# A change to a kernel

A Trainium2 kernel in raw Bass. Each change is traced through the code before it is run; then its result is given, and at the end why.

## The inputs

From the reference program:

~~~python
D_MODEL = 1024
BATCH = 1
SEQ = 256
DEPTH = 2
N_MIXERS = 2
N_SUBLAYERS = 3
ATTN_HEADS = 8
ATTN_HEAD_DIM = D_MODEL // (2 * ATTN_HEADS)
ATTN_V_DIM = 2 * ATTN_HEAD_DIM
Q_BLOCK = 128
NUM_BUCKETS = 32
MAX_DISTANCE = 128
HGRN_EXPAND = 128
HGRN_HEADS = D_MODEL // HGRN_EXPAND
HGRN_FORGET_DIM = HGRN_HEADS * HGRN_EXPAND
HGRN_HEAD_V = D_MODEL // HGRN_HEADS
HGRN_CHUNK = 64
D_FF = 2816
N_ATTN_LAYERS = (DEPTH + 1) // 2
N_HGRN_LAYERS = DEPTH // 2
EPS = 1e-6
N_ATTN_LAYERS_2 = (DEPTH + 1) // 2
N_CONV_LAYERS = DEPTH // 2
RMS_EPS = 1e-6
HEAD_DIM = 64
N_Q_HEADS = D_MODEL // HEAD_DIM
N_KV_HEADS = 4
GROUP = N_Q_HEADS // N_KV_HEADS
WINDOW = 128
ROT_DIM = HEAD_DIM // 4
ROPE_THETA = 500000.0
QKV_DIM = (N_Q_HEADS + 2 * N_KV_HEADS) * HEAD_DIM
NEG_INF = -1e30
CONV_WIDTH = 3
PEER_HEADS = 8
N_KEYS = 128
N_EXPERTS = N_KEYS * N_KEYS
PEER_TOPK = 16
QUERY_DIM = 256
QUERY_HALF = QUERY_DIM // 2
TOKEN_BLOCK = 128
_drawn_inputs = setup_inputs
def setup_inputs(seed=0):
    out = dict(first_inputs(seed))
    for name, value in second_inputs(seed + 1).items():
        if name != "x":
            out[name + "_2"] = value
    return out
def setup_inputs(seed=0):
    import zlib
    import numpy as np
    out = dict(_drawn_inputs(seed))
    spreads = {}
    factors = {'norm_g': 3.098,
     'attn_q_gain': 8.0,
     'attn_k_gain': 8.0,
     'attn_subln_gain': 5.699,
     'hgrn_out_gain': 8.0,
     'norm_ffn_2': 19.325,
     'attn_q_norm_2': 4.54,
     'attn_k_norm_2': 3.767,
     'attn_sinks_2': 34.984}
    for name, (base, spread) in spreads.items():
        noise = np.random.default_rng([zlib.crc32(name.encode()), seed]).standard_normal(out[name].shape)
        drawn = base * np.exp(spread * noise) if base else spread * noise
        out[name] = jnp.asarray(drawn.astype(out[name].dtype))
    for name, factor in factors.items():
        out[name] = (out[name] * factor).astype(out[name].dtype)
    return out
~~~

## The kernel

This version passes the check below. Parts that the changes do not touch are left out, as marked.

~~~python
import itertools
import math
from contextlib import ExitStack
import concourse.bass as bass
import numpy as np
from concourse import mybir
from concourse.alu_op_type import AluOpType as ALU
ACT = mybir.ActivationFunctionType
F32, F32R = mybir.dt.float32, mybir.dt.float32r
U32 = mybir.dt.uint32
BF16 = mybir.dt.bfloat16
F16 = mybir.dt.float16
AX = mybir.AxisListType
P = 128
T = 256
# ... lines 16 to 22 left out
CHUNK = 16
SLOTS = 4
NORMS = 10
HEADS = 8
EXP_J = 64
# ... lines 28 to 33 left out
COPIES = P // FEW
FEW_STEPS = HEADS * TOPK // COPIES
# ... lines 36 to 42 stand in the diff
MOD_PLAN = {("ffn_in", 0): (1, 0, 11), ("ffn_down", 0): (1, 0, 7), ("attn", 0): (2, 0, 3), ("ffn_in", 1): (1, 0, 11),
            ("ffn_down", 1): (1, 0, 7), ("ffn_in", 2): (1, 0, 11), ("ffn_down", 2): (1, 0, 7), ("ffn_in", 3): (1, 2, 4)}
RAW_PAIRS = 2
def raw_pairs(ph):
    return ph.pairs if ph.kind in ("swa", "query", "conv") else RAW_PAIRS
# ... lines 48 to 76 left out
class Phase:
    def __init__(self, kind, pair0, pairs, tiles, evac0, evacs, index, rp0=0):
        self.kind, self.pair0, self.pairs, self.tiles = kind, pair0, pairs, tiles
        self.evac0, self.evacs, self.index, self.rp0 = evac0, evacs, index, rp0
    def part(self, a, n):
        return Phase(self.kind, self.pair0 + a, n, self.tiles, self.evac0, self.evacs, self.index, a)
def stream_plan():
    ffn = lambda q: [("ffn_in", 11, CHUNK, 22, q), ("ffn_down", 8, KF // 2, 0, q)]
    rows = ffn(0) + [("attn", 6, CHUNK, 8, 0), ("out", 2, CHUNK, 0, 0)] + ffn(1) + ffn(2)
    rows += [("hgrn", 8, CHUNK, 12, 0), ("out", 2, CHUNK, 0, 1)] + ffn(3)
    rows += [("swa", 3, CHUNK, 6, 0), ("out", 2, CHUNK, 0, 2)]
    peer = lambda l: [("query", 4, CHUNK, 8, l)] + [(kind, HALF_CHUNKS // 2, CHUNK, 0, 2 * l + g)
                                                    for kind in ("expert_u", "expert_v") for g in range(P // EXP_J)]
    rows += peer(0) + [("conv", 6, CHUNK, 12, 0), ("out", 2, CHUNK, 0, 3)] + peer(1)
    plan, pair, evac = {}, 0, 1
    for kind, pairs, tiles, evacs, index in rows:
        plan[(kind, index)] = Phase(kind, pair, pairs, tiles, evac, evacs, index)
        pair += pairs
# ... lines 95 to 103 left out
def mods_by(plan, kind, index):
    return modulation_plan(plan)[(kind, index)][2] + 2 * MOD_PLAN[(kind, index)][2]
def pairs_of(eng, ph):
    first, end, rp0 = ph.pair0, ph.pair0 + ph.pairs, ph.rp0
    at = first
# ... lines 109 to 120 left out
def opened(eng, ph):
    first, n = MOD_PLAN.get((ph.kind, ph.index), (0, 0, ph.pairs))[1:]
    begin = 1 if (ph.kind, ph.index) == ("ffn_in", 0) else raw_pairs(ph)
    few = first + n
    cuts = [0, begin, few, ph.pairs] if ph.kind == "ffn_in" and few < ph.pairs else [0, begin, ph.pairs]
# ... lines 126 to 137 stand in the diff
    adds = lambda c: min(FEW_STEPS, max(c - DOTS - 2, 0))
    return range(FEW_STEPS + adds(m), FEW_STEPS + adds(m + 1))
def beyond_plan(ph, rp):
    first, n = MOD_PLAN[(ph.kind, ph.index)][1:]
    return not first <= rp < first + n if isinstance(rp, int) else ph.kind == "ffn_in" and first + n < ph.pairs
def each_pair(ph):
    for rp in range(ph.pairs):
        pair = ph.pair0 + rp
        yield ph.rp0 + rp, pair, pair % 2, pair // 2
def build(nc, x, cols, const, pick, lvmask, rel, bucket, c_row, ada, ffn_in, ffn_down, attn, out_w, hgrn, swa, conv,
# ... lines 148 to 150 left out
    phase_at = {ph.pair0: ph for ph in plan.values()}
# ... lines 152 to 156 left out
    with ExitStack() as ctx:
# ... lines 158 to 167 left out
        raw = at("raw", [P, SLOTS, CHUNK * P], F32, 0)
        w_lo = at("w_lo", [P, SLOTS, CHUNK * P], F32R, 0)
        w_hi = at("w_hi", [P, SLOTS, CHUNK * P], F32R, 32 * KB)
# ... lines 171 to 229 left out
        M = 184 * KB
# ... lines 231 to 263 left out
        route = at("route", [P, 3, T], F32, M + 20 * KB)
# ... lines 265 to 309 left out
        mz = psum("mz", [P, 4, 512])
# ... lines 311 to 318 left out
        hi_ready, lo_ready = sem("hi_ready"), sem("lo_ready")
# ... lines 320 to 351 left out
        best_d, best_e, rt_src, rt_mm, rt_cp = sem("best_d"), sem("best_e"), sem("rt_src"), sem("rt_mm"), sem("rt_cp")
# ... lines 353 to 362 left out
        few_in, lo_shared = sem("few_in"), sem("lo_shared")
# ... lines 364 to 384 left out
        def _(sp):
# ... lines 386 to 389 left out
            def first_weights(j):
                sp.dma_start(raw[:, j, 0:CHUNK * P], ffn_in[0][j]).then_inc(landed[j], 16)
# ... lines 392 to 401 left out
            sp.dma_start(raw[:, 2, 0:CHUNK * P], ffn_in[0][2]).then_inc(landed[2], 16)
            for s in range(MOD_STEPS - 2, MOD_STEPS):
                first_mods_in(s)
            sp.dma_start(raw[:, 3, 0:CHUNK * P], ffn_in[0][3]).then_inc(landed[3], 16)
# ... lines 406 to 408 left out
            def weights(ph, after=None):
                n = ph.tiles * P
                for rp, pair, half, lap in pairs_of(sp, ph):
                    for j in range(2):
# ... lines 413 to 415 left out
                        src = source[ph.kind][ph.index]
                        sp.dma_start(raw[:, 2 * half + j, 0:n], src[bass.ds(2 * rp + j, 1)]).then_inc(landed[2 * half + j], 16)
                    if after:
                        after(rp, half)
            def spill(l, rp):
# ... lines 421 to 427 stand in the diff
            def fetch(rp):
# ... lines 429 to 432 left out
            for ph in plan.values():
                l = ph.index // 2
                if ph.kind == "expert_u" and ph.index % 2:
                    for rp in range(ph.pairs):
# ... lines 437 to 439 left out
                elif ph.kind == "expert_v" and ph.index % 2 == 0:
                    for rp in range(2):
                        weights(ph.part(rp, 1))
                        spill(l, ph.pairs - 2 + rp)
# ... lines 444 to 450 left out
                elif ph.kind == "expert_v":
                    for rp in range(ph.pairs):
                        weights(ph.part(rp, 1))
                        if RING - 1 <= rp < ph.pairs - 1:
                            sp.wait_ge(ws_lo, HALF_CHUNKS * (2 * l + 1) + 2 * (rp + 1 - RING) + 2)
                            fetch(rp + 1)
                elif ph.pair0 == 0:
                    sp.wait_ge(bias_row, 1)
                    sp.dma_start(bias_dram, bias_sb[:]).then_inc(bias_out, 16)
                    weights(ph.part(2, ph.pairs - 2))
                elif ph.kind == "swa":
                    weights(ph.part(0, 1))
                    sp.dma_start(pick_sb[:], pick).then_inc(pick_in, 16)
                    weights(ph.part(1, ph.pairs - 1))
# ... lines 465 to 472 left out
        def _(pe):
# ... lines 474 to 494 left out
            def tile_product(outp, slot, tile0, rhs, k0, kn, last_k, wait_k=None):
                for k in range(kn):
# ... lines 497 to 499 left out
                    mm(outp, w_hi[:, slot, a:a + P], rhs[:, k0 + k].rearrange("p a t -> p (a t)"),
                       start=(k0 + k == 0), stop=False, skip_group_check=True)
                    last = mm(outp[:, 0:T], w_lo[:, slot, a:a + P], rhs[:, k0 + k, 0, :],
                              start=False, stop=(k0 + k == last_k), skip_group_check=True)
                return last
            def raw_part(n, outp, slot, tile0, k):
# ... lines 506 to 512 left out
            def raw_pair(ph, n):
                pair, half = ph.pair0, ph.pair0 % 2
                x0 = KD * (n - 1)
                def part(j, t, k):
                    return raw_part(n, pp[:, j, t], 2 * half + j, t * KD, k)
# ... lines 518 to 576 left out
                pe.wait_ge(lo_ready, 2 * pair + 2)
# ... lines 578 to 591 left out
            def first_pair(ph, n):
                pair, half = ph.pair0, ph.pair0 % 2
                def part(j, t, k):
                    return tile_product(pp[:, j, t], 2 * half + j, t * KD + k, hs, k, 1, KD - 1)
                pe.wait_ge(evac_done, ph.evac0)
                for j in range(2):
                    pe.wait_ge(lo_ready, 2 * pair + j + 1)
# ... lines 599 to 614 left out
            def products(ph, n):
# ... lines 616 to 620 left out
                raw = raw_pairs(ph) if n else 1
                for rp, pair, half, lap in each_pair(ph.part(1, raw - 1)):
                    for j in range(2):
                        pe.wait_ge(lo_ready, 2 * pair + j + 1)
# ... lines 625 to 628 left out
                for rp, pair, half, lap in pairs_of(pe, ph.part(raw, ph.pairs - raw)):
                    for j in range(2):
                        pe.wait_ge(lo_ready, 2 * pair + j + 1)
# ... lines 632 to 643 left out
            def ffn(q, n):
# ... lines 645 to 652 left out
                for rp, pair, half, lap in each_pair(ph):
                    if rp > 1:
                        pe.wait_ge(x_done, KD * n + rp - 1)
                    for j in range(2):
                        pe.wait_ge(lo_ready, 2 * pair + j + 1)
# ... lines 658 to 730 left out
            def diff_attention(n):
# ... lines 732 to 792 left out
                for rp, pair, half, lap in each_pair(ph):
                    for j in range(2):
# ... lines 795 to 797 left out
                        elif c > 1:
                            pe.wait_ge(lo_ready, 2 * pair + j + 1)
# ... lines 800 to 868 left out
            def recurrence(n):
# ... lines 870 to 916 left out
                for rp, pair, half, lap in each_pair(ph.part(1, ph.pairs - 1)):
                    for j in range(2):
                        c = 2 * rp + j
                        pe.wait_ge(lo_ready, 2 * pair + j + 1)
# ... lines 921 to 953 left out
            def swa_attention(n):
# ... lines 955 to 1027 left out
                for rp, pair, half, lap in each_pair(ph):
                    for j in range(2):
# ... lines 1030 to 1032 left out
                        elif c > 1:
                            pe.wait_ge(lo_ready, 2 * pair + j + 1)
# ... lines 1035 to 1066 left out
            def out_product(i, n, opening=halves_first):
                ph = plan[("out", i)]
                def part(j, k):
                    if k == 0:
                        pe.wait_ge(lo_ready, 2 * ph.pair0 + j + 1)
                        if i == 0:
                            pe.wait_ge(dv_in, 3 + j)
                        if i == 1:
                            pe.wait_ge(hg_v, 3 + j)
                        if i == 3:
                            pe.wait_ge(evac_done, plan[("conv", 0)].evac0 + plan[("conv", 0)].evacs + j - 1)
                    if j == 0:
                        pe.wait_ge(mix_lo, KD * i + k + 1)
                    for t in range(2):
                        last = tile_product(pp[:, j, t], 2 * (ph.pair0 % 2) + j, t * KD + k, us, k, 1, KD - 1)
                    if k == KD - 1:
                        last.then_inc(w_used, 1)
                opening(part)
                for rp, pair, half, lap in each_pair(ph.part(1, ph.pairs - 1)):
                    for j in range(2):
                        c = 2 * rp + j
                        pe.wait_ge(lo_ready, 2 * pair + j + 1)
# ... lines 1089 to 1092 left out
                        sums(n + 1, 2 * c - 4, 2 * c - 2)
            def up(ph, q, fresh=False):
# ... lines 1095 to 1102 stand in the diff
                            pe.wait_ge(gelu_done, HALF_CHUNKS * q + n - 3)
                        for t in range(2):
                            dst = pp[:, half, j, t * T:t * T + TD]
                            for k in range(KD):
                                a = (t * KD + k) * P
                                wh, wl = w_hi[:, 2 * half + j, a:a + P], w_lo[:, 2 * half + j, a:a + P]
                                mm(dst, wh, hs[:, k, 0, FEW:T], start=(k == 0), stop=False, skip_group_check=True)
                                mm(dst, wh, hs[:, k, 1, FEW:T], start=False, stop=False, skip_group_check=True)
                                last = mm(dst, wl, hs[:, k, 0, FEW:T], start=False, stop=(k == KD - 1), skip_group_check=True)
                        last.then_inc(w_used, 1)
            def turn_routes(l):
                pe.wait_ge(rt_src, l + 1)
                pe.wait_ge(few_cp, l + 1)
                for r in range(3):
                    for tb in range(TB):
                        src = gate_n[:, tb].rearrange("p h k -> p (h k)") if r == 2 else ij_f[:, r, tb]
                        last = nc.tensor.transpose(mz[:, r // 2, ((r % 2) * 2 + tb) * P:((r % 2) * 2 + tb + 1) * P], src, ident)
                last.then_inc(rt_mm, 1)
            def up_joined(ph, l, spread):
                for rp, pair, half, lap in each_pair(ph):
# ... lines 1123 to 1129 stand in the diff
                            pe.wait_ge(gelu_done, HALF_CHUNKS * (2 * l + 1) - 2 + 2 * j)
                        else:
                            pe.wait_ge(sum_done, HALF_CHUNKS * l + n - 1)
                        for t in range(2):
                            dst = pp[:, 1 - j, t]
                            for k in range(KD):
                                a = (t * KD + k) * P
                                mm(dst[:, 0:2 * TD], w_hi[:, 2 * half + j, a:a + P], hs[:, k, :, FEW:T], start=(k == 0), stop=False,
                                   skip_group_check=True)
# ... lines 1139 to 1146 stand in the diff
                pe.wait_ge(few_made, 2 * l + 1)
                pe.wait_ge(key_cp, TB * l + 2)
# ... lines 1149 to 1157 left out
            def peer(l, n):
# ... lines 1159 to 1162 left out
                for tb in range(TB):
                    for hp in range(16):
                        bank = (pp.rearrange("p a b n -> p (a b) n") if tb == 0 else mz)[:, hp // 4]
                        last = mm(bank[:, (hp % 4) * P:(hp % 4 + 1) * P], pj[:, hp, tb * P:(tb + 1) * P], key_t[:, hp],
# ... lines 1167 to 1169 left out
                pe.wait_ge(hs_ready, h_at(n) + KD)
                ph = plan[("expert_u", 2 * l)]
# ... lines 1172 to 1178 stand in the diff
                    pe.wait_ge(og_ready, g0 + n + 1)
                    if not isinstance(n, int) or g0 + n > 1:
# ... lines 1181 to 1190 left out
                def down_tile(half, j, e, k, start):
                    a = e * D + k * P
                    acc = bank_of(k)
                    mm(acc[:, 0:2 * TD], w_hi[:, 2 * half + j, a:a + P], w_split[:, j, e].rearrange("p a t -> p (a t)"),
                       start=start, stop=False, skip_group_check=True)
                    return mm(acc[:, 0:TD], w_lo[:, 2 * half + j, a:a + P], w_split[:, j, e, 0], start=False, stop=False,
                              skip_group_check=True)
                def down_waits(q, rp, pair, j):
                    pe.wait_ge(lo_ready, 2 * pair + j + 1)
# ... lines 1200 to 1208 left out
                def down_first(ph, q):
                    pair, half = ph.pair0, ph.pair0 % 2
                    down_waits(q, 0, pair, 0)
                    pe.wait_ge(g_used, g0 + STEPS)
                    pe.wait_ge(g_copied, g0 + STEPS)
# ... lines 1214 to 1226 left out
                def down_last(ph, q):
                    pair, half = ph.pair0, ph.pair0 % 2
# ... lines 1229 to 1241 left out
                assert plan[("expert_u", 2 * l + 1)].pair0 % 2 == 1
                down_first(ph, 2 * l)
                down(ph.part(1, ph.pairs - 1), 2 * l)
                ph = plan[("expert_v", 2 * l + 1)]
                down(ph.part(0, ph.pairs - 1), 2 * l + 1)
                few_fold(l)
                down_last(ph.part(ph.pairs - 1, 1), 2 * l + 1)
# ... lines 1249 to 1270 left out
        def _(act):
            link = step_counter(act, act_step)
            f = nc.scalar.activation
            def split(pair, half, lap, tiles):
                n = tiles * P
                for j in range(2):
                    split_one(pair, half, lap, n, j)
            def split_one(pair, half, lap, n, j):
                slot = 2 * half + j
                c = 2 * pair + j
                act.wait_ge(landed[slot], 16 * (lap + 1))
                if not isinstance(c, int) or c >= SLOTS:
                    act.wait_ge(w_used, c - SLOTS + 1)
                f(w_hi[:, slot, 0:n], raw[:, slot, 0:n], ACT.Copy).then_inc(hi_ready, 1)
# ... lines 1285 to 1292 left out
            def take_cross(ph, e, j, chunks_done):
                act.wait_ge(w_used, chunks_done)
                act.wait_ge(evac_done, e - 1)
                f(cross[:, j], pp[:, j, :, T:2 * T], ACT.Copy).then_inc(cross_ready, 1)
# ... lines 1297 to 1336 left out
            def norm(n, a, ph):
# ... lines 1338 to 1348 left out
                f(inv_w[:], mz[:, 0, T:2 * T], ACT.Copy).then_inc(inv_ready, 1)
# ... lines 1350 to 1365 left out
            def ffn(q, n):
# ... lines 1367 to 1377 left out
                if q == 0:
                    act.wait_ge(bias_flip, 1)
                    f(bias_t[:].rearrange("p h t -> p (h t)"), mz.rearrange("p a n -> p (a n)"), ACT.Copy).then_inc(bias_done, 1)
# ... lines 1381 to 1391 left out
            def diff_attention():
# ... lines 1393 to 1408 left out
                def keep_values(i, j, chunks_done):
                    act.wait_ge(w_used, chunks_done)
                    f(v_tok[:, :, 2 * i * P:2 * (i + 1) * P], pp[:, j, :, 0:T], ACT.Copy).then_inc(dv_in, 1)
# ... lines 1412 to 1418 left out
                def turned(h):
# ... lines 1420 to 1422 left out
                    f(probs_d[:, h % 4], mz[:, 2, 0:384], ACT.Copy).then_inc(pt_copied, 1)
# ... lines 1424 to 1434 left out
                def high(h):
                    act.wait_ge(mix_ready, h + 1)
                    f(us[:, h, 0, :], pj[:, 8 + h], ACT.Copy).then_inc(mix_hi, 1)
                load_modulation(ph, 0, 0)
                for rp, pair, half, lap in each_pair(ph):
                    for j in range(2):
                        c = 2 * rp + j
                        done = 2 * pair + j + 1
# ... lines 1443 to 1489 left out
            def recurrence():
# ... lines 1491 to 1498 left out
                def keep_values(i, j, chunks_done):
                    act.wait_ge(w_used, chunks_done)
                    f(val_tok[:, :, 2 * i * P:2 * (i + 1) * P], pp[:, j, :, 0:T], ACT.Copy).then_inc(hg_v, 1)
# ... lines 1502 to 1505 left out
                def keep_next(g):
                    act.wait_ge(level_mm[g], LEVELS + 1)
                    f(s_next[:, 2 * g:2 * g + 2].rearrange("p h t -> p (h t)"), mz[:, g, 0:T], ACT.Copy).then_inc(kept[g], 1)
# ... lines 1509 to 1514 left out
                def high(g):
                    act.wait_ge(mix_ready, KD + 2 * g + 2)
                    f(us[:, 2 * g:2 * g + 2, 0, :], pj[:, 8 + 2 * g:10 + 2 * g], ACT.Copy).then_inc(mix_hi, 2)
                act.dma_start(masks[:], lvmask).then_inc(masks_in, 16)
                for rp, pair, half, lap in each_pair(ph):
                    for j in range(2):
                        c = 2 * rp + j
                        done = 2 * pair + j + 1
# ... lines 1523 to 1567 left out
            def swa_attention():
# ... lines 1569 to 1587 left out
                def turned(h):
# ... lines 1589 to 1592 left out
                    f(probs_t[:, b].rearrange("p (c t) -> p c t", c=2), mz[:, 0:2, 0:384], ACT.Copy).then_inc(pt_copied, 1)
                def high(h):
                    act.wait_ge(o_ready, n0 + h + 1)
                    f(us[:, h, 0, :], mz[:, 2 + h % 2, 0:T], ACT.Copy).then_inc(mix_hi, 1)
                for rp, pair, half, lap in each_pair(ph):
                    for j in range(2):
# ... lines 1599 to 1608 left out
                        if c == 3:
# ... lines 1610 to 1612 left out
                            for i in range(2):
                                half_ = slice(64 * i, 64 * i + 64)
                                last = f(v_pad[:, :, :, i, half_].rearrange("p b t d -> p (b t) d"), src[:, :, half_], ACT.Copy)
# ... lines 1616 to 1629 left out
            def short_conv():
                ph = plan[("conv", 0)]
                def high(i):
                    act.wait_ge(mix_ready, KD * 2 + 2 * i + 2)
                    f(us[:, 2 * i:2 * i + 2, 0, :], ysum[:, 2 * i:2 * i + 2], ACT.Copy).then_inc(mix_hi, 2)
                for rp, pair, half, lap in each_pair(ph):
                    for j in range(2):
                        c = 2 * rp + j
                        closing = c == 2 * ph.pairs - 1
# ... lines 1639 to 1645 left out
                        if KD < c < 2 * ph.pairs - 1:
                            high(c - KD - 1)
                high(3)
            def peer(l, n):
# ... lines 1650 to 1653 left out
                for tb in range(TB):
                    act.wait_ge(key_mm, TB * l + tb + 1)
                    src = pp.rearrange("p a b n -> p (a b) n") if tb == 0 else mz
                    f(s_keys[:, tb].rearrange("p a k -> p (a k)"), src.rearrange("p a n -> p (a n)"), ACT.Copy).then_inc(key_cp, 1)
# ... lines 1658 to 1660 left out
                def up_kept(ph):
                    for rp, pair, half, lap in pairs_of(act, ph):
                        for j in range(2):
                            split_next(ph, rp, pair, half, lap, j)
                            gelu(gate_a[:, bass.ds(4 * rp + 2 * j, 2), :], pair, half, j)
                c0 = 2 * plan[("expert_v", 2 * l)].pair0
                def high(m):
# ... lines 1668 to 1674 left out
                    f(w_split[:, m % 2, :, 0], src, ACT.Copy).then_inc(ws_hi, 1)
# ... lines 1676 to 1678 left out
                def gate_copy(n):
                    u, s_ = n // 4, n % 4
                    act.wait_ge(g_used, STEPS * l + n + 1)
# ... lines 1682 to 1686 left out
                    f(gate_out[:, u % 2, :, s_ * STEP_T:(s_ + 1) * STEP_T], src[:, EXP_J:P], ACT.Copy,
                      scale=1.0 / GATE_SCALE).then_inc(g_copied, 1)
                ph = plan[("expert_u", 2 * l)]
                up_kept(ph.part(0, 9))
                act.wait_ge(few_mm, l + 1)
                f(x_rows[:], mz[:, 0:2].rearrange("p a n -> p (a n)"), ACT.Copy).then_inc(few_cp, 1)
# ... lines 1693 to 1714 stand in the diff
                            act.wait_ge(few_in, 16 * COPIES * (2 * l + 1))
                            gates = gate_n[0:FEW, 0].rearrange("p h k -> p (h k)")
# ... lines 1717 to 1719 left out
                        if n == HALF_CHUNKS - 1:
                            act.wait_ge(gate_spilled[1], unit_count(l + 1, 1))
                            act.wait_ge(g_used, STEPS * (l + 1))
# ... lines 1723 to 1726 left out
                        f(act_out[:, j], pp[:, 1 - j, :, TD:2 * TD], ACT.Copy).then_inc(cross_in, 1)
# ... lines 1728 to 1746 left out
            split_one(0, 0, 0, CHUNK * P, 0)
            act.wait_ge(norm_sum, 1)
            f(inv_rms[:], mz[:, 0, 0:TB], ACT.Sqrt, bias=eps, scale=1.0 / D).then_inc(norm_rms, 1)
            split_one(0, 0, 0, CHUNK * P, 1)
            act.wait_ge(x_hat, 2)
            for k in range(KD):
# ... lines 1753 to 1755 left out
                f(hs[:, k, 0, :], h32[:, k], ACT.Copy).then_inc(norm_hi, 1)
# ... lines 1757 to 1778 left out
        def _(dve):
# ... lines 1780 to 1782 left out
            def split_one(pair, half, n, j):
                slot = 2 * half + j
                dve.wait_ge(hi_ready, 2 * pair + j + 1)
                v.tensor_tensor(w_lo[:, slot, 0:n], raw[:, slot, 0:n], w_hi[:, slot, 0:n].bitcast(F32), ALU.subtract)\
                 .then_inc(lo_ready, 1)
# ... lines 1788 to 1798 stand in the diff
                    if pair + 1 == PAIRS:
# ... lines 1800 to 1806 left out
            def raw_low(n, k):
                dve.wait_ge(xs_hi, KD * (n - 1) + k + 1)
                x_ = xs_of(n, k)
                v.scalar_tensor_tensor(x_[:, 0:T], xT[:, k], a_mul[:, n, k:k + 1], x_[:, T + 2:2 * T + 2].bitcast(F32),
                                       ALU.mult, ALU.subtract).then_inc(xs_ready, 1)
            def shift_columns(n):
                rows = ((xs[:, 0:5], a_add[:, n, 0:5]), (xs_1[:], a_add[:, n, 5:KD])) if n == 1 else ((xs[:], a_add[:, n]),)
                for x_, add in rows:
                    link(v.tensor_copy(x_[:, :, T], add))
                    link(v.tensor_copy(x_[:, :, 2 * T + 2], add))
                    for at_ in (T, 2 * T + 2):
                        link(v.tensor_tensor(x_[:, :, at_ + 1], add, x_[:, :, at_].bitcast(F32), ALU.subtract))
            def take_raw(ph, n, c, dst):
                j = c % 2
                dve.wait_ge(inv_ready, n)
                dve.wait_ge(w_used, 2 * ph.pair0 + c + 1)
# ... lines 1823 to 1850 left out
            def modulation(ph, rp, j):
                if (ph.kind, ph.index) in mod_plan and not beyond_plan(ph, rp):
                    per, col, steps = mod_plan[(ph.kind, ph.index)]
                    rp = rp - MOD_PLAN[(ph.kind, ph.index)][1]
                    mod_columns(per, col, steps, 2 * rp + j, j, rp)
            def norm(n, a, ph):
                for k in range(a, KD):
                    raw_low(n, k)
                split_next(ph, 0, ph.pair0, ph.pair0 % 2, 0)
                dve.wait_ge(norm_rms, n + 1)
                v.reciprocal(inv_rms[:], inv_rms[:]).then_inc(norm_inv, 1)
            def norm_behind(n, c):
# ... lines 1863 to 1866 left out
                for k in range(a, b + 1):
                    if k < b:
                        v.scalar_tensor_tensor(h32[:, k], xT[:, k], a_mul[:, n, k:k + 1], inv_w[:], ALU.mult, ALU.mult).then_inc(norm_h, 1)
                    if k > a:
                        dve.wait_ge(norm_hi, h_at(n) + k)
                        v.scalar_tensor_tensor(hs[:, k - 1, 1, :], h32[:, k - 1], a_add[:, n, k - 1:k],
                                               hs[:, k - 1, 0, :].bitcast(F32), ALU.add, ALU.subtract).then_inc(hs_ready, 1)
            def add_to_x(ps, g, xk, done):
                v.scalar_tensor_tensor(xk, ps[0], g, xk, ALU.mult, ALU.add).then_inc(x_half, 1)
                dve.wait_ge(x_half, done + 1)
                v.scalar_tensor_tensor(xk, ps[1], g, xk, ALU.mult, ALU.add).then_inc(x_done, 1)
            def ffn(q, n):
                ph = plan[("ffn_in", q)]
                for rp, pair, half, lap in opened(dve, ph):
                    opening = isinstance(rp, int) and rp == 0
                    for j in range(2):
                        e, m = ph.evac0 + 2 * rp + j, KF * q + 2 * rp + j
                        raw = n and isinstance(rp, int) and rp < RAW_PAIRS
# ... lines 1885 to 1937 left out
            def out_product(i, n):
                ph = plan[("out", i)]
                if i == 0:
                    dve.wait_ge(lo_ready, 2 * ph.pair0 + 2)
# ... lines 1942 to 1956 left out
            def diff_attention():
# ... lines 1958 to 2009 left out
                def low(h):
                    dve.wait_ge(mix_hi, h + 1)
                    v.tensor_tensor(us[:, h, 1, :], pj[:, 8 + h], us[:, h, 0, :].bitcast(F32), ALU.subtract).then_inc(mix_lo, 1)
# ... lines 2013 to 2069 left out
            def recurrence():
# ... lines 2071 to 2120 left out
                def low(g):
                    dve.wait_ge(mix_hi, KD + 2 * g + 2)
                    v.tensor_tensor(us[:, 2 * g:2 * g + 2, 1, :], pj[:, 8 + 2 * g:10 + 2 * g],
                                    us[:, 2 * g:2 * g + 2, 0, :].bitcast(F32), ALU.subtract).then_inc(mix_lo, 2)
# ... lines 2125 to 2164 left out
            def swa_attention():
# ... lines 2166 to 2204 left out
                def low(h):
                    dve.wait_ge(mix_hi, 2 * KD + h + 1)
                    v.tensor_tensor(us[:, h, 1, :], mz[:, 2 + h % 2, 0:T], us[:, h, 0, :].bitcast(F32), ALU.subtract).then_inc(mix_lo, 1)
# ... lines 2208 to 2248 left out
            def short_conv():
# ... lines 2250 to 2265 left out
                def low(i):
                    k = 2 * i
                    dve.wait_ge(mix_hi, KD * 3 + k + 2)
                    v.tensor_tensor(us[:, k:k + 2, 1, :], ysum[:, k:k + 2], us[:, k:k + 2, 0, :].bitcast(F32), ALU.subtract)\
                     .then_inc(mix_lo, 2)
                v.memset(zpad[:, :, 0:2], 0.0)
                for rp, pair, half, lap in each_pair(ph):
                    for j in range(2):
                        c = 2 * rp + j
                        closing = c == 2 * ph.pairs - 1
# ... lines 2276 to 2289 left out
            def peer(l, n):
                norm(n, KD - 2, plan[("query", l)])
                projections(plan[("query", l)], n)
                def candidates(tb, h0):
                    tv = top_v[:, tb, 2 * h0:2 * h0 + 8].rearrange("p (h s) k -> p h s k", s=2)
                    a_ = tv[:, :, 0].unsqueeze(3).to_broadcast([P, 4, TOPK, TOPK])
                    b_ = tv[:, :, 1].unsqueeze(2).to_broadcast([P, 4, TOPK, TOPK])
# ... lines 2297 to 2303 stand in the diff
                    link(v.tensor_copy(sel_b[:, :, tb], sel_u[:, :, tb]))
                    tf = top_b[:, tb].rearrange("p (h s) k -> p h s k", s=2)
                    for s in range(2):
                        e = eq.rearrange("p h (k m) -> p h k m", m=TOPK)
# ... lines 2308 to 2315 stand in the diff
                few_h = lambda e: hs[:, :, e, 0:FEW].bitcast(F32).unsqueeze(2).to_broadcast([P, KD, COPIES, FEW])
                v.tensor_tensor(h_few[:], few_h(0), few_h(1), ALU.add).then_inc(few_made, 1)
                v.tensor_copy(iota_b[:], iota[:, 0:TOPK])
# ... lines 2319 to 2334 stand in the diff
                    v.scalar_tensor_tensor(fetched[b][:], fetched[b][:], 1.0, x_rows[:], ALU.mult, ALU.mult,
                                           accum_out=few_act[:, i:i + 1]).then_inc(row_used, 1)
                def few_add(i):
# ... lines 2338 to 2343 left out
                    else:
                        dve.wait_ge(row_used, FEW_STEPS * (2 * l + 1) + i)
# ... lines 2346 to 2358 stand in the diff
                    dve.wait_ge(rt_cp, l + 1)
                    v.tensor_copy(route_b[:, 0:2], route[:, 0:2])
                    link(v.tensor_scalar(route_b[:, 2], route[:, 2], GATE_SCALE, None, ALU.mult))
                    link(v.scalar_tensor_tensor(rest[:], route[:, 2], GATE_SCALE, route_b[:, 2], ALU.mult, ALU.subtract))
                    link(v.tensor_copy(route_b[:, 3], rest[:]))
# ... lines 2364 to 2379 left out
                    v.scalar_tensor_tensor(ga, spread_[:, 0:EXP_J], 1.0 / GATE_SCALE, ga, ALU.mult, ALU.mult).then_inc(g_used, 1)
# ... lines 2381 to 2395 stand in the diff
                            dve.wait_ge(gelu_done, HALF_CHUNKS * (2 * l + 1))
                        if 0 <= n - LEAD - 1 < STEPS:
                            times(n - LEAD - 1, (n - LEAD - 1) % 2)
                        if 0 <= n - LEAD + 1 < STEPS:
                            build(n - LEAD + 1, (n - LEAD + 1) % 2)
                        if rp + 1 not in POOL_HALVES:
# ... lines 2402 to 2411 left out
                def low(m):
# ... lines 2413 to 2419 left out
                    v.tensor_tensor(w_split[:, m % 2, :, 1], src, w_split[:, m % 2, :, 0].bitcast(F32), ALU.subtract).then_inc(ws_lo, 1)
                dve.wait_ge(g_used, STEPS * (l + 1))
# ... lines 2422 to 2444 left out
                for b in range(4):
                    if b < 3:
                        dve.wait_ge(y_mm, 3 * l + b + 1)
                    else:
                        dve.wait_ge(w_used, 2 * (ph.pair0 + ph.pairs))
# ... lines 2450 to 2518 left out
            split_one(0, 0, CHUNK * P, 0)
            first_columns(2)
            split_one(0, 0, CHUNK * P, 1)
# ... lines 2522 to 2553 left out
        def _(pool):
            g_ = nc.gpsimd
            def ffn(q):
                ph = plan[("ffn_in", q)]
                for rp, pair, half, lap in pairs_of(pool, ph):
                    for j in range(2):
                        m = KF * q + 2 * rp + j
                        pool.wait_ge(u_ready, m + 1)
                        tile = us[:, bass.ds(2 * rp + j, 1)]
                        g_.tensor_copy(tile[:, :, 0], u32[:, j:j + 1]).then_inc(u_hi, 1)
# ... lines 2564 to 2573 stand in the diff
                    last.then_inc(done, by)
                def fetch(i):
# ... lines 2576 to 2578 left out
                    b = row_slot(l, i)[0]
                    g_.indirect_dma_start(out=fetched[b][:], out_offset=None, in_=src,
# ... lines 2581 to 2590 stand in the diff
                    fetch(i)
# ... lines 2592 to 2598 stand in the diff
                ph = plan[("hgrn", 0)]
                def multiply_spans(g):
# ... lines 2601 to 2631 left out
            def split_attention(ph):
                pool.wait_ge(lo_ready, 2 * ph.pair0 + 2)
                for rp, pair, half, lap in each_pair(ph):
                    for j in range(2):
                        slot = 2 * (1 - half) + j
                        pool.wait_ge(hi_ready, 2 * pair + j + 3)
                        g_.tensor_tensor(w_lo[:, slot], raw[:, slot], w_hi[:, slot].bitcast(F32), ALU.subtract)\
                          .then_inc(lo_ready, 1)
            link = step_counter(pool, pool_step)
            for k in range(KD):
                pool.wait_ge(norm_hi, k + 1)
                g_.tensor_tensor(hs[:, k, 1, :], h32[:, k], hs[:, k, 0, :].bitcast(F32), ALU.subtract).then_inc(hs_ready, 1)
# ... lines 2644 to 2696 left out
def kernel(**inputs):
# ... lines 2698 to 2702 left out
    def tiles(w, order=None):
# ... lines 2704 to 2730 left out
    up = a["peer_u_2"].reshape(2, P, P, KD, P).transpose(0, 2, 4, 3, 1)
    up = up.reshape(2 * P // EXP_J, EXP_J // 2, 2, P, KD * P).transpose(0, 1, 3, 2, 4)
# ... lines 2733 to 2757 left out
~~~

## The check

Each version is built for the chip and then run in the instruction-level simulator with its race detector on. The run must end, and the outputs must be finite and agree with the reference within bounds. A version can fail by a data race, a semaphore race, a deadlock, NaN or inf, wrong values, a read of memory that it has not written, or a refusal by the build. The simulator fills memory that was never written with NaN and refuses most reads of bytes that still belong to an earlier tile.

## Change 1, to the kernel above

~~~diff
--- before.py
+++ after.py
@@ -36,7 +36,7 @@
 ROW_RING = 3
 UNITS = TD // UNIT_T
 STEPS = TD // STEP_T
-LEAD = 3
+LEAD = 1
 HALF_CHUNKS = EXP_J // 2
 RING = 4
 MOD_STEPS = 8
@@ -126,12 +126,12 @@
     for a, b in zip(cuts, cuts[1:]):
         yield from pairs_of(eng, ph.part(a, b - a))
 PIECES = 2
-DVE_HALVES = (5, 7, 9, 12, 14, 15)
+DVE_SPLITS = ((5, 1), (6, 0), (6, 1), (7, 0), (12, 0), (12, 1), (13, 0), (13, 1))
 POOL_HALVES = (2, 6, 10, 14)
 DOTS = 26
-def shared_count(l, second, rp):
-    before = (len(DVE_HALVES) + len(POOL_HALVES)) * l + len(DVE_HALVES) * second
-    return before + (POOL_HALVES if second else DVE_HALVES).index(rp) + 1
+def shared_count(l, at):
+    order = DVE_SPLITS + tuple((rp, 2) for rp in POOL_HALVES)
+    return len(order) * l + order.index(at) + 1
 def row_steps(m):
     if m < DOTS:
         return range(m * FEW_STEPS // DOTS, (m + 1) * FEW_STEPS // DOTS)
@@ -421,7 +421,7 @@
                 for j in range(2):
                     sp.wait_ge(gelu_done, HALF_CHUNKS * (2 * l + 1) + 2 * rp + j + 1)
                     sp.dma_start(act_dram[2 * rp + j], act_out[:, j]).then_inc(act_spilled[j], 16)
-                if rp % 2 and rp >= LEAD:
+                if rp % 2 == 0 and rp > LEAD:
                     u = (rp - LEAD) // 2
                     sp.wait_ge(g_copied, STEPS * l + 4 * u + 4)
                     sp.dma_start(gate_dram[u], gate_out[:, u % 2]).then_inc(gate_spilled[u % 2], 16)
@@ -1095,8 +1095,8 @@
                 for rp, pair, half, lap in each_pair(ph):
                     for j in range(2):
                         n = 2 * rp + j
-                        if j and rp in DVE_HALVES:
-                            pe.wait_ge(lo_shared, shared_count(q // 2, 0, rp))
+                        if (rp, j) in DVE_SPLITS:
+                            pe.wait_ge(lo_shared, shared_count(q // 2, (rp, j)))
                         else:
                             pe.wait_ge(lo_ready, 2 * pair + j + 1)
                         if not fresh:
@@ -1123,7 +1123,7 @@
                     for j in range(2):
                         n = 2 * rp + j
                         if j and rp in POOL_HALVES:
-                            pe.wait_ge(lo_shared, shared_count(l, 1, rp))
+                            pe.wait_ge(lo_shared, shared_count(l, (rp, 2)))
                         else:
                             pe.wait_ge(lo_ready, 2 * pair + j + 1)
                         if rp == 0:
@@ -1139,8 +1139,6 @@
                                 last = mm(dst[:, 0:TD], w_lo[:, 2 * half + j, a:a + P], hs[:, k, 0, FEW:T], start=False,
                                           stop=(k == KD - 1), skip_group_check=True)
                         last.then_inc(w_used, 1)
-                        if n == 0:
-                            turn_routes(l)
                         if 0 <= n - LEAD < STEPS:
                             spread(n - LEAD, 1 - j)
             def few_rows(l):
@@ -1172,7 +1170,9 @@
                 up(ph.part(0, 2), 2 * l, fresh=True)
                 up(ph.part(2, 6), 2 * l)
                 few_rows(l)
-                up(ph.part(8, ph.pairs - 8), 2 * l)
+                up(ph.part(8, ph.pairs - 9), 2 * l)
+                turn_routes(l)
+                up(ph.part(ph.pairs - 1, 1), 2 * l)
                 g0 = STEPS * l
                 def spread(n, b):
                     pe.wait_ge(oi_ready, g0 + n + 1)
@@ -1693,22 +1693,21 @@
                 act.wait_ge(few_made, 2 * l + 2)
                 for c in range(COPIES):
                     act.dma_start(few_idx[c * FEW:(c + 1) * FEW], id_u[:, c * FEW_STEPS:(c + 1) * FEW_STEPS]).then_inc(few_in, 16)
-                up_kept(ph.part(9, ph.pairs - 10))
+                up_kept(ph.part(9, ph.pairs - 11))
                 act.wait_ge(best_d, l + 1)
                 f(gate_e[:], gate_e[:], ACT.Exp).then_inc(best_e, 1)
+                up_kept(ph.part(ph.pairs - 2, 1))
+                act.wait_ge(rt_mm, l + 1)
+                f(route[:].rearrange("p a t -> p (a t)"), mz.rearrange("p a n -> p (a n)")[:, 0:3 * T], ACT.Copy).then_inc(rt_cp, 1)
                 up_kept(ph.part(ph.pairs - 1, 1))
                 ph = plan[("expert_u", 2 * l + 1)]
                 for rp, pair, half, lap in each_pair(ph):
                     for j in range(2):
                         n = 2 * rp + j
-                        if n == 1:
-                            act.wait_ge(rt_mm, l + 1)
-                            f(route[:].rearrange("p a t -> p (a t)"), mz.rearrange("p a n -> p (a n)")[:, 0:3 * T], ACT.Copy)\
-                             .then_inc(rt_cp, 1)
                         if n:
                             gelu_joined(n - 1)
                         split_next(ph, rp, pair, half, lap, j)
-                        if n > LEAD:
+                        if 0 <= n - LEAD - 1 < STEPS:
                             gate_copy(n - LEAD - 1)
                         if n == LEAD:
                             act.wait_ge(rt_src, l + 1)
@@ -1788,11 +1787,13 @@
             def split_even(pair, half):
                 dve.wait_ge(hi_ready, 2 * pair + 1)
                 v.tensor_tensor(w_lo[:, 2 * half], raw[:, 2 * half], w_hi[:, 2 * half].bitcast(F32), ALU.subtract).then_inc(lo_ready, 2)
-            def split_odd(l, rp):
+            def split_here(l, i):
+                rp, j = DVE_SPLITS[i]
                 pair = plan[("expert_u", 2 * l)].pair0 + rp
-                slot = 2 * (pair % 2) + 1
-                dve.wait_ge(hi_ready, 2 * pair + 2)
-                v.tensor_tensor(w_lo[:, slot], raw[:, slot], w_hi[:, slot].bitcast(F32), ALU.subtract).then_inc(lo_shared, 1)
+                slot = 2 * (pair % 2) + j
+                dve.wait_ge(hi_ready, 2 * pair + j + 1)
+                v.scalar_tensor_tensor(w_lo[:, slot], raw[:, slot], 1.0, w_hi[:, slot].bitcast(F32), ALU.mult, ALU.subtract)\
+                 .then_inc(lo_shared, 1)
             def split_next(ph, rp, pair, half, j):
                 tiles = ph.tiles
                 if isinstance(pair, int):
@@ -2297,7 +2298,8 @@
                     link(v.tensor_tensor(cand.rearrange("p h (a b) -> p h a b", b=TOPK), a_, b_, ALU.add))
                     for h in range(4):
                         top16(best_v[:, tb, h0 + h], best_i[:, tb, h0 + h], cand[:, h])
-                def look_up(tb):
+                def look_up(l, tb):
+                    split_here(l, 4 * tb)
                     v.tensor_copy(top_b[:, tb], top_i[:, tb])
                     v.tensor_scalar(sel_u[:, 0, tb], best_i[:, tb], 4, None, ALU.logical_shift_right)
                     link(v.tensor_scalar(sel_u[:, 1, tb], best_i[:, tb], 15, None, ALU.bitwise_and))
@@ -2308,8 +2310,11 @@
                         wide = [P, HEADS, TOPK, TOPK]
                         link(v.tensor_tensor(e, sel_b[:, s, tb].unsqueeze(3).to_broadcast(wide),
                                              iota_b[:].unsqueeze(1).unsqueeze(1).to_broadcast(wide), ALU.is_equal))
+                        split_here(l, 4 * tb + 1 + 2 * s)
                         link(v.tensor_tensor(e, e, tf[:, :, s].unsqueeze(2).to_broadcast(wide), ALU.mult))
                         link(v.tensor_reduce(ij_f[:, s, tb].rearrange("p (h k) -> p h k", k=TOPK), e, AX.X, ALU.add))
+                        if s == 0:
+                            split_here(l, 4 * tb + 2)
                 dve.wait_ge(key_mm, TB * l + TB)
                 dve.wait_ge(key_cp, TB * l + TB)
                 dve.wait_ge(hs_ready, h_at(n) + KD)
@@ -2319,16 +2324,12 @@
                 for tb in range(TB):
                     for hp in range(16):
                         top16(top_v[:, tb, hp], top_i[:, tb, hp], s_keys[:, tb, hp])
-                        if tb and hp == 10:
-                            split_odd(l, DVE_HALVES[2])
                     for h0 in (0, 4):
                         candidates(tb, h0)
-                    split_odd(l, DVE_HALVES[3 * tb])
-                    look_up(tb)
+                    look_up(l, tb)
                     if tb == 0:
                         link(v.scalar_tensor_tensor(id_f[:], ij_f[0:FEW, 0, 0], float(P), ij_f[0:FEW, 1, 0], ALU.mult, ALU.add))
                         v.tensor_scalar(id_u[:], id_f[:], float(P * P - 1), float(P * P * l), ALU.min, ALU.add).then_inc(few_made, 1)
-                        split_odd(l, DVE_HALVES[1])
                 def few_dot(i):
                     b, landed_ = row_slot(l, i)
                     dve.wait_ge(row_in[b], landed_)
@@ -2346,13 +2347,11 @@
                         v.scalar_tensor_tensor(y_rows[:], src[:], few_w[:, i:i + 1], y_rows[:], ALU.mult, ALU.add).then_inc(row_used, 1)
                 v.tensor_tensor(gate_e[:], best_v[:], best_v[:, :, :, 0:1].to_broadcast([P, TB, HEADS, TOPK]), ALU.subtract)\
                  .then_inc(best_d, 1)
-                split_odd(l, DVE_HALVES[4])
                 dve.wait_ge(best_e, l + 1)
                 link(v.tensor_reduce(gsum[:, 0], gate_e[:], AX.X, ALU.add))
                 link(v.reciprocal(gsum[:, 1], gsum[:, 0]))
                 v.tensor_tensor(gate_n[:], gate_e[:], gsum[:, 1].unsqueeze(3).to_broadcast([P, TB, HEADS, TOPK]), ALU.mult)\
                  .then_inc(rt_src, 1)
-                split_odd(l, DVE_HALVES[5])
                 g0 = STEPS * l
                 def take_routes():
                     dve.wait_ge(few_cp, l + 1)
@@ -2381,15 +2380,14 @@
                 if l == 0:
                     link(v.tensor_copy(iota_rep[:], iota.unsqueeze(1).unsqueeze(3).to_broadcast([P, STEP_G, P, 2])))
                 ph = plan[("expert_u", 2 * l + 1)]
-                dve.wait_ge(lo_ready, 2 * ph.pair0 + 2)
                 def join(n):
                     dve.wait_ge(cross_in, HALF_CHUNKS * l + n + 1)
                     v.tensor_tensor(act_out[:, n % 2], act_out[:, n % 2], pp[:, 1 - n % 2, :, 0:TD], ALU.add).then_inc(sum_done, 1)
+                take_routes()
+                dve.wait_ge(lo_ready, 2 * ph.pair0 + 2)
                 for rp, pair, half, lap in each_pair(ph):
                     for j in range(2):
                         n = 2 * rp + j
-                        if n == 1:
-                            take_routes()
                         if n:
                             join(n - 1)
                         if n == LEAD + 1:
@@ -2564,10 +2562,10 @@
                         pool.wait_ge(u_hi, m + 1)
                         g_.tensor_tensor(tile[:, :, 1], u32[:, j:j + 1], tile[:, :, 0].bitcast(F32), ALU.subtract).then_inc(u_lo, 1)
             def experts(l):
-                def split(pair, half, j, done, by=1):
+                def split(pair, half, j, done, by=1, pieces=1):
                     slot = 2 * half + j
                     pool.wait_ge(hi_ready, 2 * pair + j + 1)
-                    n = CHUNK * P // PIECES
+                    n = CHUNK * P // pieces
                     for a in range(0, CHUNK * P, n):
                         last = g_.tensor_tensor(w_lo[:, slot, a:a + n], raw[:, slot, a:a + n], w_hi[:, slot, a:a + n].bitcast(F32),
                                                 ALU.subtract)
@@ -2581,10 +2579,14 @@
                                           in_offset=bass.IndirectOffsetOnAxis(ap=few_idx[:, k:k + 1], axis=0)).then_inc(row_in[b], 16)
                 ph = plan[("expert_u", 2 * l)]
                 pool.wait_ge(lo_ready, 2 * ph.pair0 + 2)
+                by = 1
                 for rp, pair, half, lap in each_pair(ph):
                     for j in range(2):
-                        if not (j and rp + 1 in DVE_HALVES):
-                            split(pair + 1, 1 - half, j, lo_ready, 2 if rp + 1 in DVE_HALVES else 1)
+                        if (rp + 1, j) in DVE_SPLITS:
+                            by += 1
+                        else:
+                            split(pair + 1, 1 - half, j, lo_ready, by)
+                            by = 1
                 pool.wait_ge(few_in, 16 * COPIES * (2 * l + 1))
                 pool.wait_ge(rt_src, l + 1)
                 for i in range(ROW_RING):
@@ -2592,7 +2594,7 @@
                 ph = plan[("expert_u", 2 * l + 1)]
                 for rp, pair, half, lap in each_pair(ph):
                     if rp in POOL_HALVES:
-                        split(pair, half, 1, lo_shared)
+                        split(pair, half, 1, lo_shared, pieces=PIECES)
                 for i in range(ROW_RING, 2 * FEW_STEPS):
                     fetch(i)
             def recurrence():
~~~

### Trace

1. The hunks in order.
- `LEAD` 3 to 1: shifts spread, times, build, gate_copy and the spill by two chunks.
- `DVE_SPLITS` holds eight (rp, j) entries; `shared_count` now numbers 8 + 4 = 12 `lo_shared` counts per layer.
- SP `spill`: parity and bound of the gate unit store (`gate_out`, `g_copied`, `gate_spilled`).
- PE `up` and `up_joined`: waits on `lo_shared` or `lo_ready`; `turn_routes` (`mz` banks 0 and 1, `rt_mm`) moves before the last pair of the even half.
- ACT: `up_kept` is cut into rp 9..13, 14, 15; the `route` copy moves before rp 15; `gate_copy` gets a bound.
- DVE: `split_here` replaces `split_odd`, placed inside `look_up`; `take_routes` moves before the odd loop.
- Pool: accumulates `by` on `lo_ready`, and uses one piece instead of two there.

2. Does `lo_ready` still count properly? `EXP_J = 64` gives `HALF_CHUNKS = 32` and 16 pairs. Pool visits (1,0) to (16,1). At (5,0) it adds 1; (5,1), (6,0), (6,1), (7,0) are skipped, so `by` reaches 5; (7,1) adds 5. The total is then 2·pair7+2, exactly what PE asks at (7,1). (12,0) to (13,1) are skipped and (14,0) adds 5, giving 2·pair14+1, again what PE asks. The last trip, rp = 15, splits the odd half's pair 0 with 1 each, reaching 2·pair0+2 of that half, which DVE awaits with `dve.wait_ge(lo_ready, 2 * ph.pair0 + 2)`. No pending `by` remains.

3. Does `lo_shared` match its waits? `split_here(l, 4 * tb)`, then `4 * tb + 1` (s = 0), `4 * tb + 2` (after s = 0), `4 * tb + 3` (s = 1) issue 0,1,2,3 and then 4..7. PE waits for (5,1) at 12l+1, (7,0) at 12l+4, (13,1) at 12l+8. Pool's four use 12l+9..12. Can a Pool increment meet a DVE wait? Pool passes `pool.wait_ge(rt_src, l + 1)` first, and `rt_src` is raised by DVE after the eighth split. For layer 1, DVE passes joins that need PE past the Pool halves first. Closed.

4. Is the new split legal and ordered? It computes raw·1.0 − w_hi with `scalar_tensor_tensor`, SBUF operands, same shape [P, 2048], all starting at partition 0, so the Trainium skill's VectorE hang condition on different quadrants is not met. `raw` and `w_lo` share offset 0, so it works in place, element for element; the skill's overlap warning concerns single-source operations with shifted ranges, and here the ranges coincide. `dve.wait_ge(hi_ready, 2 * pair + j + 1)` orders it after ACT's read and, through `landed`, the DMA. Consumption is gated by `lo_shared`, and `w_used` follows on PE. The value is the same as before.

5. Can DVE and ACT wait in a cycle? ACT at (rp, j) splits (rp+1, j), then does gelu (rp, j).
- Index 0 needs hi(5,1), made by ACT at (4,1), whose split precedes its gelu.
- Index 3 needs hi(7,0), at ACT (6,0), behind gelu(5,1), which needs PE (5,1) and hence index 0, already issued.
- Index 4 needs hi(12,0), ACT at (11,0). ACT first passes `few_made` 2l+2, raised after `look_up(l, 0)` and before `tb` 1. PE `few_rows` comes after pair 7, which needs only indices 0..3.
- Index 7 needs hi(13,1), at ACT (12,1), behind gelu(12,0), which needs index 4.
All point backwards in DVE order.

6. Do the exponent and the routes chain close? ACT runs rp 9..13, then `best_d`, which DVE raises after index 7; gelu(13) needs index 7 as well. `best_e` releases `rt_src`. ACT runs rp 14; PE finishes rp 14 and enters `turn_routes`, waiting on `rt_src` and `few_cp`, both already reachable. ACT then waits `rt_mm` and copies `route`; only afterwards does it do gelu(15). PE rp 15 at n = 30 needs gelu count 32q+27, covered by rp ≤ 13. No cycle.

7. Is `mz` free at the new place? `few_rows` wrote banks read by the `x_rows` copy, closed by `few_cp`; the key copy is closed by `key_cp`. `up` writes only `pp`. The next writer that could touch `mz` is `spread(0)` at n = 1: it waits `oi_ready`, raised in `build(0)`, which follows `take_routes` and its `dve.wait_ge(rt_cp, l + 1)`. The copy has completed by then, whichever bank spread uses.

8. Could the earlier `route` write hit another tile? `route` sits at M + 20 KB, 3 KiB. Neighbouring allocations are left out. DVE's lookup scratch is finished before `rt_src`, which orders the copy through `turn_routes`. Layer 1's copy follows layer 0's readers for the same reason. No printed reader of the even half's last pair lies there.

9. Do the LEAD offsets agree? Old code ran `gate_copy(0..27)` over n = 4..31 unguarded, so STEPS = 28 and units = 7. New: build(0) at DVE n = 0, spread(0) at n = 1, times(0) and gate_copy(0) at n = 2; last spread n = 28, last copy n = 29; the new bound stops steps 28 and 29. Bank `1 - j` at n is step (n−1) mod 2, equal to the parity `times` uses. The gelu wait at `n == LEAD + 1` is still immediately before times(0). build(2) at n = 2 follows times(0), as it did at n = 4.

10. First trips of the odd half: ACT n = 0 raises `cross_in`; DVE n = 1 joins 0 and builds 1; ACT n = 1 does gelu(0) and the gates DMA after `rt_src` and the first `few_in` total; PE does spread(0). At n = 2 DVE joins 1, does times(0); ACT copies step 0. PE spread(2) at n = 3 reuses the bank after the ACT n = 2 copy. No loop.

11. Is the unit store complete? Even rp above 1 gives rp 2,4,..,14 and u = 0,1,..,6. Unit u's last copy is step 4u+3 at n = 4u+5, inside rp 2u+2. `spill` waits for gelu of that same chunk, which ACT does one iteration later than the copy. rp 14 is spilled in the `expert_v` branch (`ph.pairs - 2 + rp`, rp = 0). `gate_copy(8)` at n = 10 reuses buffer 0 after unit 0's spill at rp 2: three pairs of slack, as before. The wait on `gate_spilled[1]` at n = 31 concerns unit 5, stored at rp 12, so it can complete.

12. `take_routes` ahead of the `lo_ready` wait: it needs `few_cp` and `rt_cp`, both given by ACT before rp 15 and without DVE help. Pool's last splits follow ACT rp 15, so DVE's later wait is met. Gate DMA at n = 1 instead of 3: ACT has itself awaited the first `few_in` total, so Pool's wait for that total cannot be met by mixed increments.

13. Partial phases: `ph.part(9, 5)` and `ph.part(14, 1)` go through `pairs_of`, whose body is left out; single-pair parts at either parity already appear in `weights(ph.part(rp, 1))`.

14. No fault follows from the printed lines. The riskiest new access is `spread(0)` two chunks earlier against the `route` copy out of `mz`, closed by `dve.wait_ge(rt_cp, l + 1)` ahead of `build(0)`. Residual risk lies in unprinted overlays near `route`. The forecast is a pass.

Verdict before the run: it passes the check (chance of passing: 85 in 100).

### Result

The version passed the check. It also gave the right result on a Trainium2 chip.

## Why change 1 passed

A near version deadlocked:

~~~text
DeadlockException: Deadlock detected!
simulate(): machine quiescent with 7 timeline(s) still parked — deadlock:
  Core 0: DVE waits for ACT, ACT waits for DVE.
  The program has branches, so an instruction said to be still to come may never run.
  Core 0: DVE is stuck at I-26533 (TensorTensor, kernel.py:2385): cross_in (Sem236) is 30 and must be >= 31. ACT I-21325 (Activation, kernel.py:1726) would add 1, but comes 3 instructions after I-21321, where ACT is stuck; 33 more instructions would add to it.
[cut]
~~~

From that version to this one:

~~~diff
--- before.py
+++ after.py
@@ -1708,5 +1708,5 @@
                             gelu_joined(n - 1)
                         split_next(ph, rp, pair, half, lap, j)
-                        if n > LEAD:
+                        if 0 <= n - LEAD - 1 < STEPS:
                             gate_copy(n - LEAD - 1)
                         if n == LEAD:
~~~

The easiest place to break is the tail of the odd half on ACT. With `LEAD = 1`, `n - LEAD - 1` reaches 29 at n = 31, yet STEPS is 28: the old lead of 3 ended at `gate_copy(27)`, and the near version's message fits that count. DVE produces steps only under `if 0 <= n - LEAD - 1 < STEPS:`. ACT now carries the same bound, so its last copy is step 27 at n = 29.

The near version kept `if n > LEAD:`. At n = 30 ACT calls `gate_copy(28)`, whose `act.wait_ge(g_used, STEPS * l + n + 1)` asks for 29 in layer 0. DVE raises `g_used` 28 times there; the next increment belongs to layer 1. The message has DVE parked with cross_in 30, needing 31: that is `join(30)`, and the increment comes from ACT's n = 30 trip, after the copy. It adds that 33 more instructions would raise cross_in: chunk 31 and layer 1's 32. ACT's parked instruction is likely that `g_used` wait, since the message does not name its semaphore.

The rule comes from the code and the message: a consumer loop must stop at the producer's last step. The old lead met this without a guard.

The trace in hindsight. Step 9 decided it: it counted STEPS as 28, the last copy at n = 29, and the bound stopping steps 28 and 29. It did not work out the hang those two would cause. The 28 was inferred from the old unguarded loop, since `TD` and `STEP_T` are not printed with values; the near version's stop at cross_in 30 supports it.

Step 12 is false in saying `few_cp` and `rt_cp` come "without DVE help": `turn_routes` waits `rt_src`, and `few_rows` waits `few_made`, both raised by DVE. They come earlier in DVE's order, so no cycle follows.

Steps 5, 8 and 13 leaned on left-out lines (`split_next`, the neighbours of `route`, `pairs_of`); the passing run met no fault there.

To carry over. When a pipeline lead is shortened in a loop of fixed length, recompute the last step each engine reaches, and check that every consumer has the producer's upper bound, here ACT's `gate_copy` against DVE's `times`.
